# A change to a kernel

A Trainium2 kernel in Tile for eight cores. Each change is traced through the code before it is run; then its result is given, and at the end why.

## The inputs

From the reference program:

~~~python
D_MODEL = 1024
BATCH = 1
SEQ = 512
DEPTH = 1
DEC_BATCH = 1
DEC_SEQ = 1024
PAST_LEN = 128
HEAD_DIM = 64
N_HEADS = D_MODEL // HEAD_DIM
A_HEADS = N_HEADS // 2
A_KV_HEADS = 2
A_GROUP = A_HEADS // A_KV_HEADS
A_RADIUS = 128
B_HEADS = N_HEADS - A_HEADS
B_DILATIONS = ((128, 1), (512, 4), (2048, 16))
A_WIDTH = A_HEADS * HEAD_DIM
A_KV_WIDTH = A_KV_HEADS * HEAD_DIM
B_WIDTH = B_HEADS * HEAD_DIM
MIX_WIDTH = A_WIDTH + B_WIDTH
IN_WIDTH = A_WIDTH + 2 * A_KV_WIDTH + 3 * B_WIDTH
N_EXPERTS = 16
N_GROUPS = 4
EXPERTS_PER_GROUP = N_EXPERTS // N_GROUPS
TOP_K = 2
D_EXPERT = 256
D_SHARED = 256
DEEPNORM_ALPHA = (2 * DEPTH) ** 0.25
DEEPNORM_BETA = (8 * DEPTH) ** -0.25
LN_EPS = 1e-5
RMS_EPS = 1e-6
kernel_name = "hybrid_bidir_window_dilated_moe_encoder"
_drawn_inputs = setup_float32
def setup_float32(seed: int = 0) -> dict:
    key = jax.random.key(0)
    ks = jax.random.split(key, 22)
    nrm = jax.random.normal
    f32 = jnp.float32
    col_scale = jnp.concatenate([
        jnp.ones((A_WIDTH + A_KV_WIDTH,), f32),
        jnp.full((A_KV_WIDTH,), DEEPNORM_BETA, f32),
        jnp.ones((2 * B_WIDTH,), f32),
        jnp.full((B_WIDTH,), DEEPNORM_BETA, f32)])
    return {
        "x_prompt": nrm(ks[0], (BATCH, SEQ, D_MODEL), f32),
        "x_sample": nrm(ks[1], (DEC_BATCH, DEC_SEQ, D_MODEL), f32),
        "w_in": nrm(ks[2], (DEPTH, D_MODEL, IN_WIDTH), f32) * D_MODEL ** -0.5 * col_scale,
        "sink_a": nrm(ks[3], (DEPTH, A_HEADS), f32),
        "norm_a": 1.0 + 0.02 * nrm(ks[4], (DEPTH, A_WIDTH), f32),
        "norm_b": 1.0 + 0.02 * nrm(ks[5], (DEPTH, B_WIDTH), f32),
        "w_out": nrm(ks[6], (DEPTH, MIX_WIDTH, D_MODEL), f32) * MIX_WIDTH ** -0.5 * DEEPNORM_BETA,
        "ln1_g": 1.0 + 0.02 * nrm(ks[7], (DEPTH, D_MODEL), f32),
        "ln1_b": 0.02 * nrm(ks[8], (DEPTH, D_MODEL), f32),
        "w_router": nrm(ks[9], (D_MODEL, N_EXPERTS), f32) * D_MODEL ** -0.5,
        "router_bias": 0.01 * nrm(ks[10], (N_EXPERTS,), f32),
        "w_gate": nrm(ks[11], (DEPTH, N_EXPERTS, D_MODEL, D_EXPERT), f32) * D_MODEL ** -0.5,
        "w_up": nrm(ks[12], (DEPTH, N_EXPERTS, D_MODEL, D_EXPERT), f32) * D_MODEL ** -0.5,
        "w_down": nrm(ks[13], (DEPTH, N_EXPERTS, D_EXPERT, D_MODEL), f32) * D_EXPERT ** -0.5 * DEEPNORM_BETA,
        "ws_gate": nrm(ks[14], (DEPTH, D_MODEL, D_SHARED), f32) * D_MODEL ** -0.5,
        "ws_up": nrm(ks[15], (DEPTH, D_MODEL, D_SHARED), f32) * D_MODEL ** -0.5,
        "ws_down": nrm(ks[16], (DEPTH, D_SHARED, D_MODEL), f32) * D_SHARED ** -0.5 * DEEPNORM_BETA,
        "ln2_g": 1.0 + 0.02 * nrm(ks[17], (DEPTH, D_MODEL), f32),
        "ln2_b": 0.02 * nrm(ks[18], (DEPTH, D_MODEL), f32),
    }
def setup_float32(seed=0):
    import zlib
    import numpy as np
    out = dict(_drawn_inputs(seed))
    spreads = {}
    factors = {}
    for name, (base, spread) in spreads.items():
        noise = np.random.default_rng([zlib.crc32(name.encode()), seed]).standard_normal(out[name].shape)
        drawn = base * np.exp(spread * noise) if base else spread * noise
        out[name] = __import__('jax').numpy.asarray(drawn.astype(out[name].dtype))
    for name, factor in factors.items():
        out[name] = (out[name] * factor).astype(out[name].dtype)
    return out
def setup_inputs():
    return {k: jnp.asarray(v).astype(jnp.bfloat16) for k, v in setup_float32(0).items()}
~~~

## The kernel

This version passes the check below. Parts that the changes do not touch are left out, as marked.

~~~python
import contextlib
import ml_dtypes
import numpy as np
import concourse.bass as bass
from concourse import mybir
from concourse.replica_groups import get_cc_xor_peer_info
BF = mybir.dt.bfloat16
F32 = mybir.dt.float32
OP = mybir.AluOpType
AF = mybir.ActivationFunctionType
AX = mybir.AxisListType
ALL = ("core_a", "core_b", "hbm")
CAP = 48
# ... lines 14 to 68 left out
def strided(T, base, d, r, i0, n):
    return T[:, base + d * i0: base + d * (i0 + n)].rearrange("p (i r) -> p r i", r=d)[:, r, :]
def kernel(tc, ins, outs):
    nc = tc.nc
    pid = nc.partition_id()
    V, A, P, T = nc.vector, nc.scalar, nc.gpsimd, nc.tensor
# ... lines 75 to 79 left out
    def attention_true_max(cp, mixT, qT, kv, vk, V1, sink, ident):
        with tc.psum_pool(name="tmp", bufs=2) as pp, tc.sbuf_pool(name="tms", bufs=2, side="right") as sb:
            dist = sb.tile([128, 1920], F32, name="dist", bufs=1)
            nc.sync.dma_start(out=dist[:], in_=ds_d[0])
            slope = sb.tile([128, 2], F32, name="slope", bufs=1)
            nc.sync.dma_start(out=slope[:], in_=sl_d[bass.ds(pid, 1), :].partition_broadcast(128).rearrange("p a b -> p (a b)"))
            sinkf = sb.tile([128, 1], F32, name="sinkf", bufs=1)
            V.tensor_copy(out=sinkf[:], in_=sink[:])
            for hd in range(2):
                part = slice(64 * hd, 64 * hd + 64)
                keys = kv if hd == 0 else vk
                vals = slice(0, 64) if hd == 0 else slice(128, 192)
                bias = sb.tile([128, 1920], F32, name="bias", bufs=1)
                nc.sync.dma_start(out=bias[:], in_=ds_d[1 + hd])
                V.scalar_tensor_tensor(out=bias[:], in0=dist[:], scalar=slope[:, hd:hd + 1], in1=bias[:], op0=OP.mult, op1=OP.add)
                for seq in range(2):
                    base, L = 512 * seq, 512 * (seq + 1)
                    for qb in range(L // 128):
                        sm = sb.tile([128, 1024], F32, name="sm")
                        for c in range(0, L, 512):
                            ps = pp.tile([128, 512], F32, name="ps")
                            T.matmul(ps[:], qT[part, base + qb * 128:base + qb * 128 + 128], keys[part, base + c:base + c + 512], start=True, stop=True)
                            x = 896 - 128 * qb + c
                            V.scalar_tensor_tensor(out=sm[:, c:c + 512], in0=ps[:], scalar=0.125, in1=bias[:, x:x + 512], op0=OP.mult, op1=OP.add)
# ... lines 104 to 107 left out
                        V.tensor_scalar(out=st[:, 1:2], in0=st[:, 0:1], scalar1=-1.0, scalar2=None, op0=OP.mult)
                        A.activation(out=sm[:, 0:L], in_=sm[:, 0:L], func=AF.Exp, bias=st[:, 1:2], accum_out=st[:, 2:3])
                        if hd == 0:
                            A.activation(out=st[:, 3:4], in_=sinkf[:], func=AF.Exp, bias=st[:, 1:2])
                            V.tensor_tensor(out=st[:, 2:3], in0=st[:, 2:3], in1=st[:, 3:4], op=OP.add)
                        V.reciprocal(out=st[:, 2:3], in_=st[:, 2:3])
                        pn = sb.tile([128, 1024], BF, name="pn")
                        V.tensor_scalar(out=pn[:, 0:L], in0=sm[:, 0:L], scalar1=st[:, 2:3], scalar2=None, op0=OP.mult)
                        pt = pp.tile([128, 8, 128], BF, name="pt")
                        pT = sb.tile([128, 8, 128], BF, name="pT")
                        for k in range(L // 128):
                            T.transpose(pt[:, k], pn[:, k * 128:k * 128 + 128], ident)
                        V.tensor_copy(out=pT[:, 0:L // 128], in_=pt[:, 0:L // 128])
                        po = pp.tile([128, 128], F32, name="po")
                        for k in range(L // 128):
                            T.matmul(po[part], V1[:, base // 128 + k, vals], pT[:, k], start=(k == 0), stop=(k == L // 128 - 1))
                        j0 = 128 + 16 * qb if seq == 0 else 16 * qb
                        V.tensor_copy(out=mixT[part, :, j0:j0 + 16], in_=po[part].rearrange("p (j s) -> p s j", s=8))
    def body(slow, bad):
        A.preload_act_table_set("natural_log_exp_and_others")
        with tc.sbuf_pool(name="const", bufs=1) as cp:
            att_stack = contextlib.ExitStack()
            ap = att_stack.enter_context(tc.sbuf_pool(name="att", bufs=1, side="right"))
# ... lines 131 to 133 left out
            def wcols(c0):
                return w_in[0, :, bass.ds(c0, 64)].rearrange("(t p) c -> p t c", p=128)
# ... lines 136 to 143 left out
            hm = ap.tile([128, 1408], BF, name="hm")
            nc.sync.dma_start(out=cb[:], in_=cb_d[:, :])
            sink = cp.tile([128, 1], BF, name="sink")
# ... lines 147 to 154 left out
            nc.scalar.dma_start(out=sink[:], in_=ins["sink_a"][:, bass.ds(pid, 1)].partition_broadcast(128).rearrange("p a b -> p (a b)"))
            nc.sync.dma_start_transpose(out=xT[:, :, 512:1024], in_=xs[0, 0:512, :])
            nc.sync.dma_start(out=hm[:], in_=hm_d[bass.ds(pid, 1), :, :].rearrange("o p c -> (o p) c"))
            nc.sync.dma_start_transpose(out=xT[:, :, 1024:1536], in_=xs[0, 512:1024, :])
            g1T = cp.tile([128, 2, 8], BF, name="g1T")
            nc.sync.dma_start(out=g1T[:, 0], in_=ins["ln1_g"][0, :].rearrange("(t p) -> p t", p=128), allow_slow_non_contiguous=True)
            nc.sync.dma_start(out=g1T[:, 1], in_=ins["ln1_b"][0, :].rearrange("(t p) -> p t", p=128), allow_slow_non_contiguous=True)
            wr = cp.tile([128, 8, 16], BF, name="wr")
            nc.sync.dma_start(out=wr[:], in_=ins["w_router"][:, :].rearrange("(t p) e -> p t e", p=128))
            w_out = ins["w_out"]
            wor = cp.tile([128, 1024], BF, name="wor")
            nc.sync.dma_start(out=wor[0:64], in_=w_out[0, bass.ds(pid * 64, 64), :])
            nc.sync.dma_start(out=wor[64:128], in_=w_out[0, bass.ds(pid * 64 + 512, 64), :])
            ident = cb[:, 0:128]
# ... lines 169 to 177 left out
            nc.sync.dma_start(out=nrm[64:128, :], in_=ins["norm_b"][0, :].rearrange("(r p) -> p r", p=64), allow_slow_non_contiguous=True)
            rb = cp.tile([128, 16], BF, name="rb")
            nc.sync.dma_start(out=rb[:], in_=ins["router_bias"][:].partition_broadcast(128))
            held = []
            wo = cp.tile([128, 8, 1024], BF, name="wo")
            held.append(lambda: nc.sync.dma_start(out=wo[0:64], in_=w_out[0, 0:512, :].rearrange("(r p) c -> p r c", p=64)))
            held.append(lambda: nc.sync.dma_start(out=wo[64:128], in_=w_out[0, 512:1024, :].rearrange("(r p) c -> p r c", p=64)))
            wsg = cp.tile([128, 8, 256], BF, name="wsg")
            wsu = cp.tile([128, 8, 256], BF, name="wsu")
            wsgn = cp.tile([128, 8, 256], BF, name="wsgn")
            wsun = cp.tile([128, 8, 256], BF, name="wsun")
            held.append(lambda: nc.sync.dma_start(out=wsg[:], in_=ins["ws_gate"][0].rearrange("(t p) f -> p t f", p=128)))
            held.append(lambda: nc.sync.dma_start(out=wsu[:], in_=ins["ws_up"][0].rearrange("(t p) f -> p t f", p=128)))
            lnp = cp.tile([128, 4, 1024], BF, name="lnp")
            for i, nm in enumerate(["ln1_g", "ln1_b", "ln2_g", "ln2_b"]):
                held.append(lambda i=i, nm=nm: nc.sync.dma_start(out=lnp[:, i, :], in_=ins[nm][0, :].partition_broadcast(128)))
            lnq = cp.tile([128, 4, 512], BF, name="lnq")
            for i, nm in enumerate(["ln1_g", "ln1_b", "ln2_g", "ln2_b"]):
                for k in range(2):
                    held.append(lambda i=i, nm=nm, k=k: nc.sync.dma_start(out=lnq[64 * k:64 * k + 64, i, :], in_=ins[nm][0, 512 * k:512 * k + 512].partition_broadcast(64)))
            wsd = cp.tile([128, 2, 1024], BF, name="wsd")
            held.append(lambda: nc.sync.dma_start(out=wsd[:], in_=ins["ws_down"][0].rearrange("(t p) f -> p t f", p=128)))
            wg = cp.tile([128, 2, 8, 256], BF, name="wg")
            wu = cp.tile([128, 2, 8, 256], BF, name="wu")
# ... lines 202 to 208 stand in the diff
            ones = cp.tile([128, 512], BF, name="ones")
            V.memset(ones[:], 1.0)
            lzero = cp.tile([128, 128], BF, name="lzero")
# ... lines 212 to 219 stand in the diff
            g1f = cp.tile([128, 2, 8], F32, name="g1f")
            gal = cp.tile([128, 8], F32, name="gal")
            mixT = cp.tile([128, 8, 192], BF, name="mixT")
            mx = cp.tile([128, 8, 192], BF, name="mx")
            cs = cp.tile([128, 2, 16], F32, name="cs")
            wl = cp.tile([128, 2, 16], BF, name="wl")
            wlr = cp.tile([128, 8, 32], BF, name="wlr")
            wlr2 = cp.tile([128, 8, 32], BF, name="wlr2")
            def a2a(dst, src, pat, kind="rearrange"):
                with tc.collective(replica_groups=GROUPS, shared_outs=[dst], sems=1, **STREAM[slow]) as cc:
                    (recv,) = cc.sems
                    inc = cc.remote_dma_broadcast_einops(dst, src, remote_sem=recv, **{kind: pat})
                    cc.wait_inc(recv, inc, acquire=[dst])
            def a2a_pieces(steps, dst, pat):
                with tc.collective(replica_groups=GROUPS, shared_outs=dst, sems=len(steps), **STREAM[slow]) as cc:
                    sent = []
                    for recv, step in zip(cc.sems, steps):
                        to, src = step()
                        sent.append((recv, cc.remote_dma_broadcast_einops(to, src, remote_sem=recv, rearrange=pat), to))
                    for recv, inc, to in sent:
                        cc.wait_inc(recv, inc, acquire=[to])
            def gather(cc, recv, dst, src, stores):
                for arm in tc.SwitchCoreId([mybir.EngineType.Pool, mybir.EngineType.SP], n=256):
# ... lines 243 to 255 left out
            def transposes(dst, full, packed, ti):
                if ti == 0:
                    for t in range(8):
                        T.transpose(dst[:, t], full[:, t * 128:t * 128 + 128], ident)
                    return [(slice(4 * k, 4 * k + 4), dst[:, 4 * k:4 * k + 4]) for k in range(2)]
                for t in range(4):
                    T.transpose(dst[:, 2 * t:2 * t + 2].rearrange("p a n -> p (a n)"), packed[:, t * 128:t * 128 + 128], ident)
                return [(slice(4 * k, 4 * k + 4), dst[:].rearrange("p (t k) n -> p k t n", k=2)[:, k]) for k in range(2)]
            last_pv = []
            def keep_warm(pool, n, tag, after):
                w = pool.tile([128, 512], F32, name="warm", tag=tag)
                with tc.issue_after(after.ins):
                    for _ in range(n):
                        T.matmul(w[:], lzero[:], ones[:], start=True, stop=True)
            def hold(dma, ins):
                tc.add_manual_dep(dma.ins, ins.ins.name, mybir.DependencyInfo(mybir.DependencyClass.Sync, mybir.DependencyReason.DATA), reason="after the exchange")
            qT = ap.tile([128, 1536], BF, name="qT")
            vk = ap.tile([128, 1536], BF, name="vk")
            kv = ap.tile([128, 1536], BF, name="kv")
            kvs = ap.tile([128, 8, 192], BF, name="kvs")
            kvr = ap.tile([128, 8, 192], BF, name="kvr")
            V1 = ap.tile([128, 12, 192], BF, name="V1")
            V4 = ap.tile([128, 12, 128], BF, name="V4")
            P.memset(V1[:], 1.0)
            P.memset(V4[:], 1.0)
            lo_, hi_ = slice(0, 64), slice(64, 128)
            guard = cp.tile([128, 40], F32, name="guard")
            P.memset(guard[:], 0.0)
            slots = iter(range(39))
            def watch(rows):
                i = next(slots)
                return guard[rows, i:i + 1]
            def pin(op):
                return tc.keep_in_program_order(op)
            def mm(*args, **kw):
                return pin(T.matmul(*args, skip_group_check=True, **kw))
            attn = contextlib.ExitStack()
            accp = attn.enter_context(tc.psum_pool(name="accp", bufs=1))
            ep = attn.enter_context(tc.sbuf_pool(name="ep", bufs=4))
            pj = None
            def project(ch, g):
                c = slice(ch * 512, ch * 512 + 512)
                ps = pj.tile([128, 512], F32, name="proj", tag="pj")
                for t in range(8):
                    mm(ps[:], w2[:, t, g * 128:(g + 1) * 128], xT[:, t, c], start=(t == 0), stop=(t == 7))
                if g == 1:
                    pin(A.copy(out=vk[:, c], in_=ps[:]))
                else:
                    pin(V.tensor_copy(out=qT[:, c], in_=ps[:]))
            def key4(M, seq):
                if seq == 0:
                    return [strided(M, 0, 4, r, 0, 128) for r in range(4)]
                return [strided(M, 512, 4, r, kb * 128, 128) for r in range(4) for kb in range(2)]
            def tiles_of(M, lo, hi):
                return [M[:, i * 128:i * 128 + 128] for i in range(lo, hi)]
            def vtrans(dst, tiles, part):
                pst = pj.tile([128, 8, 64], BF, name="vtr", tag="pj")
                for i in range(len(tiles)):
                    pin(T.transpose(pst[:, i], tiles[i][part], ident[part, part]))
                pin(V.tensor_copy(out=dst, in_=pst[:, 0:len(tiles)]))
            def new_acc(init, tag):
                a = accp.tile([128, 512], F32, name="acc" + tag, tag=tag)
                mm(a[:], init[:], ones[:], start=True, stop=False)
                return a
            def pv(accs, lhsT, parr, q0, n):
                q = q0
                while q < q0 + n:
                    e = min(q0 + n, (q // 512 + 1) * 512)
                    last_pv[:] = [mm(accs[q // 512][:, q % 512:q % 512 + e - q], lhsT, parr[:, q - q0:e - q0], start=False, stop=False)]
                    q = e
            def finish(a, j0, c0, c1, num, den):
                n = c1 - c0
                den_sb = ep.tile([128, 1024], F32, name="den_sb", bufs=2)
                pin(A.activation(out=den_sb[num, 0:n], in_=a[den, c0:c1], func=AF.Ln))
                pin(A.activation(out=den_sb[num, 0:n], in_=den_sb[num, 0:n], func=AF.Exp, scale=-1.0, accum_out=watch(num)))
                pin(V.tensor_tensor(out=mixT[num, :, j0:j0 + n // 8], in0=a[num, c0:c1].rearrange("p (j s) -> p s j", s=8),
                                    in1=den_sb[num, 0:n].rearrange("p (j s) -> p s j", s=8), op=OP.mult))
            def softmax_part(s, a, b, masks):
                e = ep.tile([128, 1024], BF, name="e")
                p = ep.tile([128, 1024], BF, name="p")
                pin(A.activation(out=e[:, a:b], in_=s[:, a:b], func=AF.Exp, scale=0.125, accum_out=watch(slice(0, 128))))
                for c0, c1, m in masks:
                    pin(V.tensor_tensor(out=p[:, c0:c1], in0=e[:, c0:c1], in1=m, op=OP.mult))
                return p
            def band_b(sp, seq, kb0, n):
                base, L = 512 * seq, 512 * (seq + 1)
                s = sp.tile([128, 256 * n], F32, name="s")
                info = []
                for u in range(n):
                    kb = kb0 + u
                    lo, hi = max(0, kb * 128 - 64), min(L, kb * 128 + 192)
                    off = u * 256 + lo - (kb * 128 - 64)
                    info.append((kb, lo, hi, off))
                    mm(s[:, off:off + hi - lo], vk[hi_, base + kb * 128:base + kb * 128 + 128], qT[hi_, base + lo:base + hi], start=True, stop=True)
                a, b = info[0][3], info[-1][3] + info[-1][2] - info[-1][1]
                p = softmax_part(s, a, b, [(c, min(c - c % 512 + 512, b), hm[:, 384 + c % 512:384 + min(512, b - c + c % 512)]) for c in ([a] if b <= 512 else [a, 512])])
                def values(accs):
                    for kb, lo, hi, off in info:
                        pv(accs, V1[:, base // 128 + kb, 64:192], p[:, off:off + hi - lo], lo, hi - lo)
                return values
            def dilated_b(sp, seq, r0):
                k4 = key4(vk, seq)
                if seq == 0:
                    s = sp.tile([128, 512], F32, name="s")
                    for r in range(4):
                        mm(s[:, r * 128:r * 128 + 128], k4[r][hi_], strided(qT, 0, 4, r, 0, 128)[hi_], start=True, stop=True)
                    p = softmax_part(s, 0, 512, [(128 * r, 128 * r + 128, hm[:, 896:1024]) for r in range(4)])
                    def values(accs):
                        for r in range(4):
                            mm(strided(accs[0], 0, 4, r, 0, 128), V4[:, r, :], p[:, 128 * r:128 * r + 128], start=False, stop=False)
                    return values
                s = sp.tile([128, 1024], F32, name="s")
                for i in range(2):
                    for kb in range(2):
                        c = 512 * i + 256 * kb
                        mm(s[:, c:c + 256], k4[(r0 + i) * 2 + kb][hi_], strided(qT, 512, 4, r0 + i, 0, 256)[hi_], start=True, stop=True)
                p = softmax_part(s, 0, 1024, [(512 * i, 512 * i + 512, hm[:, 896:1408]) for i in range(2)])
                def values(accs):
                    for i in range(2):
                        for kb in range(2):
                            for bk in range(2):
# ... lines 377 to 399 stand in the diff
                        mm(w[:], lzero[:], ones[:], start=True, stop=True)
                warm(6)
                for ti, n in TOK:
                    pst = pj.tile([128, 8, n], BF, name="xot", tag="pj")
                    (t0, p0), (t1, p1) = transposes(pst, x0, x0p, ti)
                    V.tensor_copy(out=xoT[:, t0, ti * 128:ti * 128 + n], in_=p0)
                    A.copy(out=xoT[:, t1, ti * 128:ti * 128 + n], in_=p1)
                for g in range(2):
                    ps = pj.tile([128, 192], F32, name="kvp", tag="pj")
                    for t in range(8):
                        for k in range(2):
                            mm(ps[64 * k:64 * k + 64], wkv[:, t, 128 * k + 64 * g:128 * k + 64 * g + 64], xoT[:, t], start=(t == 0), stop=(t == 7))
                    src = ps[:].unsqueeze(1).to_broadcast([128, 4, 192])
                    if g == 0:
                        V.tensor_copy(out=kvs[:, 0:4], in_=src)
                    else:
                        A.copy(out=kvs[:, 4:8], in_=src)
                for i in range(3):
                    P.tensor_copy(out=kvr[:, 0, i:i + 1], in_=xT[:, 7, 512 * i + 511:512 * i + 512])
                a2a(kvr[:], kvs[:], "R p S t -> S p R t")
                got_kv = P.tensor_copy(out=kv[:, 0:512].rearrange("p (j c) -> p j c", c=8), in_=kvr[:, :, 128:192].rearrange("p c j -> p j c"))
                P.tensor_copy(out=kv[:, 512:1536].rearrange("p (j c) -> p j c", c=8), in_=kvr[:, :, 0:128].rearrange("p c j -> p j c"))
                for load in held[:2]:
# ... lines 423 to 435 stand in the diff
                vtrans(V4[:, 0:4, 64:128], key4(vk, 0), lo_)
                vtrans(V1[:, 0:4, 128:192], tiles_of(vk, 0, 4), lo_)
                if not slow:
                    accs = [new_acc(lzero, "a")]
                    todo = [band_b(sp, 0, 0, 2), band_b(sp, 0, 2, 2)]
                project(1, 1)
                if not slow:
                    todo.append(dilated_b(sp, 0, 0))
                    todo[0](accs)
                    todo[1](accs)
                project(1, 0)
                if not slow:
# ... lines 448 to 513 stand in the diff
            att_stack.close()
            gsum = cp.tile([128, 2], F32, name="gsum")
            V.tensor_reduce(out=gsum[:, 0:1], in_=guard[:], axis=AX.X, op=OP.add)
            V.tensor_scalar(out=gsum[:, 1:2], in0=gsum[:, 0:1], scalar1=1e13, scalar2=None, op0=OP.is_lt)
            a2a(mx[:], mixT[:], "R p S t -> S p R t")
            with tc.sbuf_pool(name="moe", bufs=1) as mp:
                zn0 = mp.tile([128, 1024], BF, name="zn0")
                zn1 = mp.tile([128, 512], BF, name="zn1")
                x1b = mp.tile([128, 1024], BF, name="x1b")
                x1p = mp.tile([128, 512], BF, name="x1p")
                x1T = mp.tile([128, 8, 192], BF, name="x1T")
                sc = mp.tile([128, 2, 16], F32, name="sc")
                def halves_of(z, ti):
                    return [z[:, 0], z[:, 1]] if ti == 0 else [z[:]]
                def moments(parts, mv, st=None):
                    done = st is not None
                    if not done:
                        st = mp.tile([128, 2, 6], F32, name="st", bufs=2)
                    for h, part in enumerate(parts):
                        if h or not done:
                            V.bn_stats(out=st[:, h], in_=part)
                    if len(parts) == 1:
                        P.tensor_copy(out=st[0:64, 1], in_=st[64:128, 0])
                        V.tensor_copy(out=st[64:128, 1], in_=st[0:64, 0])
                    V.bn_aggr(out=mv, in_=st[:])
                def rsqrt_of(mv, rs, nm):
                    A.activation(out=rs, in_=mv[:, :, 1], func=AF.Ln, bias=eps[:, 1:2])
                    A.activation(out=rs, in_=rs, func=AF.Exp, scale=-0.5)
                    V.scalar_tensor_tensor(out=nm, in0=mv[:, :, 0], scalar=-1.0, in1=rs, op0=OP.mult, op1=OP.mult)
                def weigh(zn, prm, g, b, out, hs_, eng):
                    eng.tensor_tensor(out=out[:, hs_], in0=zn[:, hs_], in1=prm[:, g, hs_], op=OP.mult)
                    eng.tensor_tensor(out=out[:, hs_], in0=out[:, hs_], in1=prm[:, b, hs_], op=OP.add)
                def layer_norm2(parts, out, st=None):
                    mv = mp.tile([128, 1, 2], F32, name="mv", bufs=2)
                    rs = mp.tile([128, 2], F32, name="rs", bufs=2)
                    zn = mp.tile([128, 1024], BF, name="zn", bufs=2)
                    moments(parts, mv[:, 0], st)
                    rsqrt_of(mv, rs[:, 0:1], rs[:, 1:2])
                    for h, part in enumerate(parts):
                        hs_ = slice(h * 512, h * 512 + 512)
                        A.activation(out=zn[:, hs_], in_=part, func=AF.Identity, scale=rs[:, 0:1], bias=rs[:, 1:2])
                        weigh(zn, lnp if len(parts) == 2 else lnq, 2, 3, out, hs_, V)
                        yield hs_
                def both_halves(z, lhsT, rhs0, rhs1, start, stop):
                    T.matmul(z[0:64], lhsT, rhs0, start=start, stop=stop, skip_group_check=True)
                    return T.matmul(z[64:128], lhsT, rhs1, start=start, stop=stop, skip_group_check=True)
# ... lines 560 to 566 left out
                S = mp.tile([128, 2, 2, 8, CAP], BF, name="S")
# ... lines 568 to 570 left out
                if slow:
                    zacc = [mp.tile([128, 512], F32, name="zacc%d" % i) for i in range(3)]
                def build_s(e, rd):
                    for ti in range(2):
                        V.tensor_tensor(
                            out=S[:, e, ti], in0=iota1[:, rd * CAP:rd * CAP + CAP].unsqueeze(1).to_broadcast([128, 8, CAP]),
                            in1=pm1[:, ti].rearrange("p (s e) -> p s e", e=2)[:, :, e:e + 1].to_broadcast([128, 8, CAP]), op=OP.is_equal)
                silus = []
                def swiglu(out, pg, pu, shape):
                    t = mp.tile([128] + shape, BF, name="sw%d" % shape[-1], bufs=2)
                    silus.append(A.activation(out=t[:], in_=pg, func=AF.Silu))
                    V.tensor_tensor(out=out, in0=t[:], in1=pu, op=OP.mult)
# ... lines 583 to 588 left out
                def shared_weights(pool, last):
                    P.tensor_tensor(out=wsgn[:], in0=wsg[:], in1=g1f[:, 0].unsqueeze(2).to_broadcast([128, 8, 256]), op=OP.mult)
                    P.tensor_tensor(out=wsun[:], in0=wsu[:], in1=gal[:].unsqueeze(2).to_broadcast([128, 8, 256]), op=OP.mult)
                    pb = pool.tile([128, 2, 2], F32, name="pb", tag="z1")
                    with after(last):
                        for k, w in enumerate((wsg, wsu)):
                            for ft in range(2):
                                for t in range(8):
                                    T.matmul(pb[:, k, ft:ft + 1], w[:, t, ft * 128:ft * 128 + 128], g1T[:, 1, t:t + 1], start=(t == 0), stop=(t == 7))
                    return pb
                sbias = mp.tile([128, 2, 2], F32, name="sbias")
                def shared_transposes(pool):
                    for ti, n in TOK:
                        xtp = pool.tile([128, 8, n], BF, name="xtp", tag="z%d" % ti)
                        for t, part in transposes(xtp, zn0, zn1, ti):
                            last = A.copy(out=x1T[:, t, ti * 128:ti * 128 + n], in_=part)
                    with after(last):
                        A.preload_act_table_set("silu_and_others")
                def shared_expert(pool, ft):
                    pgu = pool.tile([128, 2, 192], F32, name="pgu", tag=("z2", "z0")[ft])
                    for k, w in enumerate((wsgn, wsun)):
                        for t in range(8):
                            T.matmul(pgu[:, k], w[:, t, ft * 128:ft * 128 + 128], x1T[:, t], start=(t == 0), stop=(t == 7))
                    return pgu
                def shared_gate(pgu, ft):
                    sw = mp.tile([128, 192], BF, name="sw", bufs=2)
                    A.activation(out=sw[:], in_=pgu[:, 0], func=AF.Silu, bias=sbias[:, 0, ft:ft + 1])
                    V.scalar_tensor_tensor(out=hs[:, ft], in0=pgu[:, 1], scalar=sbias[:, 1, ft:ft + 1], in1=sw[:], op0=OP.add, op1=OP.mult)
                shared_pool = contextlib.ExitStack()
                shp = shared_pool.enter_context(tc.psum_pool(name="shp", bufs=1))
                with tc.psum_pool(name="zp", bufs=1) as zp:
# ... lines 620 to 622 left out
                    first = V.tensor_tensor(out=sq[:, 0:5], in0=mx[:, 0:5], in1=mx[:, 0:5], op=OP.mult)
                    for e in range(2):
                        for w, src, pat in ((wg, "w_gate", "(t p) f -> p t f"), (wu, "w_up", "(t p) f -> p t f"), (wd, "w_down", "(t p) f -> p t f")):
                            hold(nc.sync.dma_start(out=w[:, e], in_=ins[src][0, e].rearrange(pat, p=128)), first)
                    A.activation(out=sq[:, 5:8], in_=mx[:, 5:8], func=AF.Square)
                    for h in range(2):
                        T.matmul(zps[0][:, h], ident, x0[:, h * 512:h * 512 + 512], start=True, stop=False, skip_group_check=True)
                    T.matmul(zps[1][:], ident, x0p[:], start=True, stop=False, skip_group_check=True)
                    T.matmul(lgt[:].rearrange("p t k e -> p (t k e)"), lzero[:], ones[:, 0:64], start=True, stop=False, skip_group_check=True)
                    for t in range(8):
                        T.matmul(lg[0], xoT[:, t, 0:128], rw[:, :, t], start=False, stop=False, skip_group_check=True)
                        both_halves(lg[1], xoT[:, t, 128:192], rw[:, :, t], rw[:, :, t], False, False)
                    ms = zp.tile([128, 512], F32, name="ms", tag="ms")
                    for r in range(8):
                        last_ms = T.matmul(ms[:, 0:192], bd, sq[:, r], start=(r == 0), stop=(r == 7))
                    A.activation(out=rstd[:], in_=ms[:, 0:192], func=AF.Ln, bias=eps[:, 0:1])
                    A.activation(out=rstd[:], in_=rstd[:], func=AF.Exp, scale=-0.5)
                    for r in range(8):
                        V.scalar_tensor_tensor(out=mxn[:, r], in0=mx[:, r], scalar=nrmf[:, r:r + 1], in1=rstd[:], op0=OP.mult, op1=OP.mult)
                    keep_warm(shp, 5, "z0", last_ms)
                    for r in range(8):
                        l = mxn[:, r, 0:128]
                        for h in range(2):
                            T.matmul(zps[0][:, h], l, wo[:, r, h * 512:h * 512 + 512], start=False, stop=(r == 7), skip_group_check=True)
                        T.matmul(lg[0], l, wlr2[:, r], start=False, stop=(r == 7), skip_group_check=True)
                    for r in range(8):
                        l = mxn[:, r, 128:192]
                        both_halves(zps[1], l, wo[:, r, 0:512], wo[:, r, 512:1024], False, r == 7)
                        last_z = both_halves(lg[1], l, wlr2[:, r], wlr2[:, r], False, r == 7)
                    keep_warm(shp, 12, "z0", last_z)
# ... lines 653 to 659 left out
                    V.tensor_reduce(out=l1[:], in_=lgt[:].rearrange("p t k e -> p t e k"), axis=AX.X, op=OP.add)
# ... lines 661 to 696 left out
                    cmpg, eqg, _ = rank_parts(gs[:], 2, "g", V)
# ... lines 698 to 846 left out
                                py = yp.tile([128, 512], F32, name="py")
# ... lines 848 to 886 left out
~~~

## The check

Each version is built for the chip and then run in the instruction-level simulator with its race detector on. The run must end, and the outputs must be finite and agree with the reference within bounds. A version can fail by a data race, a semaphore race, a deadlock, NaN or inf, wrong values, a read of memory that it has not written, or a refusal by the build. The simulator fills memory that was never written with NaN and refuses most reads of bytes that still belong to an earlier tile. Tile gives a tile its slot at its first write; tiles of one tag take their slots in the order in which the code first writes them, while other ready work may be reordered; a deadlock over slots is found when the kernel is built. The race detector takes semaphore waits and drains, with what follows from them, as order. Queue order serves between TensorE's matmuls and transposes, except in the row-tile case below; on another engine it does not order a compute instruction's write after an earlier compute instruction's read, whatever the distance. It also counts as data races, when nothing orders them, two engines on one PSUM bank and 32-partition quadrant, reads included; two matmuls from different row tiles of one tiling mode into one bank and quadrant; and two Pool instructions in which different Q7 cores both read or both write the same 16 partitions, the cores being counted from each operand's start partition. A wait on an engine's compute instruction covers its earlier compute instructions. Most reads of SBUF or PSUM bytes last written under another tensor's name are refused, padding included.

## Change 1, to the kernel above

~~~diff
--- before.py
+++ after.py
@@ -202,7 +202,6 @@
             wd = cp.tile([128, 2, 2, 1024], BF, name="wd")
             nrmf = cp.tile([128, 8], F32, name="nrmf")
             esink = cp.tile([128, 1], F32, name="esink")
-            A.activation(out=esink[:], in_=sink[:], func=AF.Exp)
             eps = cp.tile([128, 2], F32, name="eps")
             P.memset(eps[:, 1:2], 1e-5 / ALPHA ** 2)
             P.memset(eps[:, 0:1], 1e-6)
@@ -212,8 +211,6 @@
             V.memset(lzero[:], 0.0)
             lsink = cp.tile([128, 128], BF, name="lsink")
             V.memset(lsink[:], 0.0)
-            V.tensor_copy(out=lsink[0:1, 64:128], in_=esink[0:1, :].to_broadcast([1, 64]))
-            V.tensor_tensor(out=lsink[32:33, 64:128], in0=esink[32:33, :].to_broadcast([1, 64]), in1=lsink[0:1, 64:128], op=OP.subtract)
             rw32 = cp.tile([128, 2, 8, 16], F32, name="rw32")
             rwu = cp.tile([128, 2, 2, 8, 16], BF, name="rwu")
             rw = cp.tile([128, 2, 8, 16], BF, name="rw")
@@ -377,23 +374,49 @@
                                 c = 512 * i + 256 * kb + 128 * bk
                                 mm(strided(accs[bk], 0, 4, r0 + i, 0, 128), V4[:, 4 + (r0 + i) * 2 + kb, :], p[:, c:c + 128], start=False, stop=False)
                 return values
-            def band_a(sp, seq, kb0):
+            def band_a(sp, seq, kb0, n):
                 base, nkb = 512 * seq, 4 * (seq + 1)
-                s = sp.tile([128, 1024], F32, name="s")
+                s = sp.tile([128, 512 * n], F32, name="s")
                 info = []
-                for u in range(2):
+                for u in range(n):
                     kb = kb0 + u
                     lo, hi = max(0, kb - 1) * 128, min(nkb, kb + 2) * 128
                     off = 128 + 384 * u + lo - (kb - 1) * 128
                     info.append((kb, lo, hi, off))
                     mm(s[:, off:off + hi - lo], kv[lo_, base + kb * 128:base + kb * 128 + 128], qT[lo_, base + lo:base + hi], start=True, stop=True)
-                a, b = info[0][3], info[1][3] + info[1][2] - info[1][1]
-                p = softmax_part(s, a, b, [(a, 512, hm[:, a - 128:384]), (512, b, hm[:, 0:b - 512])])
+                a, b = info[0][3], info[-1][3] + info[-1][2] - info[-1][1]
+                p = softmax_part(s, a, b, [(a, min(b, 512), hm[:, a - 128:min(b, 512) - 128])] + ([(512, b, hm[:, 0:b - 512])] if n == 2 else []))
                 def values(accs):
                     for kb, lo, hi, off in info:
                         pv(accs, V1[:, base // 128 + kb, 0:128], p[:, off:off + hi - lo], lo, hi - lo)
                 return values
-            with tc.psum_pool(name="pj", bufs=3) as pj, tc.psum_pool(name="sp", bufs=2) as sp:
+            woT = ap.tile([128, 8, 128], BF, name="woT")
+            def router_wo():
+                pst = pj.tile([128, 8, 128], BF, name="wot", tag="pj")
+                for t in range(8):
+                    pin(T.transpose(pst[:, t], wor[:, t * 128:t * 128 + 128], ident))
+                pin(V.tensor_copy(out=woT[:], in_=pst[:]))
+            def router_sums():
+                pc = pj.tile([128, 2, 16], F32, name="pc", tag="pj")
+                for t in range(8):
+                    for k in range(2):
+                        mm(pc[:], ones[:, 0:128], rwu[:, k, :, t], start=(t + k == 0), stop=(t + k == 8))
+                pin(V.tensor_copy(out=cs[:], in_=pc[:]))
+                pin(V.scalar_tensor_tensor(out=rw32[:, 0], in0=cs[:, 0].unsqueeze(1).to_broadcast([128, 8, 16]), scalar=-1.0 / 1024, in1=rw32[:, 0], op0=OP.mult, op1=OP.add))
+                pin(V.tensor_copy(out=rw[:, 0], in_=rw32[:, 0]))
+                pin(V.tensor_tensor(out=rw[:, 1], in0=rw32[:, 0], in1=rw[:, 0], op=OP.subtract))
+            def router_rows():
+                pw = pj.tile([128, 16], F32, name="pw", tag="pj")
+                for t in range(8):
+                    for k in range(2):
+                        mm(pw[:], woT[:, t], rw[:, k, t], start=(t + k == 0), stop=(t + k == 8))
+                pin(V.tensor_copy(out=wl[:, 0], in_=pw[:]))
+                pin(V.tensor_tensor(out=wl[:, 1], in0=pw[:], in1=wl[:, 0], op=OP.subtract))
+                a2a(wlr[:], wl[:].rearrange("p a e -> p (a e)"), "R p c -> S p R c", "repeat")
+                arrived = P.tensor_copy(out=wlr2[:], in_=wlr[:])
+                for load in held[2:]:
+                    hold(load(), arrived)
+            with tc.psum_pool(name="pj", bufs=2) as pj, tc.psum_pool(name="sp", bufs=2) as sp:
                 def warm(n):
                     w = pj.tile([128, 512], F32, name="warm", tag="pj")
                     for _ in range(n):
@@ -423,13 +446,8 @@
                     hold(load(), got_kv)
                 with tc.issue_after(got_kv.ins):
                     P.tensor_scalar(out=nrmf[:], in0=nrm[:], scalar1=1.0 / ALPHA, scalar2=None, op0=OP.mult)
-                    for i in range(2):
-                        P.tensor_tensor(out=rw32[:, i], in0=wr[:], in1=g1T[:, i].unsqueeze(2).to_broadcast([128, 8, 16]), op=OP.mult)
-                    P.tensor_copy(out=rwu[:, 0], in_=rw32[:])
-                    P.tensor_tensor(out=rwu[:, 1], in0=rw32[:], in1=rwu[:, 0], op=OP.subtract)
                     P.tensor_copy(out=g1f[:], in_=g1T[:])
                     P.tensor_scalar(out=gal[:], in0=g1f[:, 0], scalar1=1.0 / ALPHA, scalar2=None, op0=OP.mult)
-                    P.tensor_copy(out=guard[:, 39:40], in_=esink[:])
                 warm(3)
                 project(0, 1)
                 project(0, 0)
@@ -448,66 +466,61 @@
                     todo[2](accs)
                     finish(accs[0], 128, 0, 512, hi_, lo_)
                 vtrans(V1[:, 4:8, 128:192], tiles_of(vk, 4, 8), lo_)
+                pin(A.activation(out=esink[:], in_=sink[:], func=AF.Exp))
+                P.tensor_copy(out=guard[:, 39:40], in_=esink[:])
+                pin(V.tensor_copy(out=lsink[0:1, 64:128], in_=esink[0:1, :].to_broadcast([1, 64])))
+                pin(V.tensor_tensor(out=lsink[32:33, 64:128], in0=esink[32:33, :].to_broadcast([1, 64]), in1=lsink[0:1, 64:128], op=OP.subtract))
+                for i in range(2):
+                    pin(V.tensor_tensor(out=rw32[:, i], in0=wr[:], in1=g1T[:, i].unsqueeze(2).to_broadcast([128, 8, 16]), op=OP.mult))
+                pin(V.tensor_copy(out=rwu[:, 0], in_=rw32[:]))
+                pin(V.tensor_tensor(out=rwu[:, 1], in0=rw32[:], in1=rwu[:, 0], op=OP.subtract))
+                router_wo()
                 project(2, 1)
+                router_sums()
+                vtrans(V1[:, 0:4, 0:64], tiles_of(kv, 0, 4), hi_)
+                if not slow:
+                    todo = [band_a(sp, 0, 0, 1), band_a(sp, 0, 1, 1)]
+                    acc_a = [new_acc(lsink, "a")]
                 project(2, 0)
+                if not slow:
+                    todo[0](acc_a)
+                    todo.append(band_a(sp, 0, 2, 1))
+                    todo[1](acc_a)
+                    todo.append(band_a(sp, 0, 3, 1))
+                router_rows()
                 vtrans(V1[:, 8:12, 128:192], tiles_of(vk, 8, 12), lo_)
                 vtrans(V4[:, 4:12, 64:128], key4(vk, 1), lo_)
-            woT = ap.tile([128, 8, 128], BF, name="woT")
-            def router_wo():
-                pst = pj.tile([128, 8, 128], BF, name="wot", tag="pj")
-                for t in range(8):
-                    pin(T.transpose(pst[:, t], wor[:, t * 128:t * 128 + 128], ident))
-                pin(V.tensor_copy(out=woT[:], in_=pst[:]))
-            def router_sums():
-                pc = pj.tile([128, 2, 16], F32, name="pc", tag="pj")
-                for t in range(8):
-                    for k in range(2):
-                        mm(pc[:], ones[:, 0:128], rwu[:, k, :, t], start=(t + k == 0), stop=(t + k == 8))
-                V.tensor_copy(out=cs[:], in_=pc[:])
-                V.scalar_tensor_tensor(out=rw32[:, 0], in0=cs[:, 0].unsqueeze(1).to_broadcast([128, 8, 16]), scalar=-1.0 / 1024, in1=rw32[:, 0], op0=OP.mult, op1=OP.add)
-                V.tensor_copy(out=rw[:, 0], in_=rw32[:, 0])
-                V.tensor_tensor(out=rw[:, 1], in0=rw32[:, 0], in1=rw[:, 0], op=OP.subtract)
-            def router_rows():
-                pw = pj.tile([128, 16], F32, name="pw", tag="pj")
-                for t in range(8):
-                    for k in range(2):
-                        mm(pw[:], woT[:, t], rw[:, k, t], start=(t + k == 0), stop=(t + k == 8))
-                V.tensor_copy(out=wl[:, 0], in_=pw[:])
-                V.tensor_tensor(out=wl[:, 1], in0=pw[:], in1=wl[:, 0], op=OP.subtract)
-                a2a(wlr[:], wl[:].rearrange("p a e -> p (a e)"), "R p c -> S p R c", "repeat")
-                arrived = P.tensor_copy(out=wlr2[:], in_=wlr[:])
-                for load in held[2:]:
-                    hold(load(), arrived)
-            with tc.psum_pool(name="pj1", bufs=1) as pj, tc.psum_pool(name="sp2", bufs=2) as sp:
-                beside = {1: lambda: router_wo(), 2: lambda: vtrans(V1[:, 0:4, 0:64], tiles_of(kv, 0, 4), hi_),
-                          3: lambda: vtrans(V1[:, 4:12, 0:64], tiles_of(kv, 4, 12), hi_), 5: lambda: router_sums(), 7: lambda: router_rows()}
-                accs = {}
-                def accumulators(key):
-                    if key not in accs:
-                        accs[key] = [new_acc(lzero if key == "b1" else lsink, tag) for tag in (["a"] if key == "a0" else ["b0", "b1"])]
-                    return accs[key]
-                units = [("b1", lambda: band_b(sp, 1, 0, 4), []), ("b1", lambda: band_b(sp, 1, 4, 4), []),
-                         ("b1", lambda: dilated_b(sp, 1, 0), []), ("b1", lambda: dilated_b(sp, 1, 2), [(0, 0, 0, 512), (1, 64, 0, 512)]),
-                         ("a0", lambda: band_a(sp, 0, 0), []), ("a0", lambda: band_a(sp, 0, 2), [(0, 128, 0, 512)]),
-                         ("a1", lambda: band_a(sp, 1, 0), []), ("a1", lambda: band_a(sp, 1, 2), []),
-                         ("a1", lambda: band_a(sp, 1, 4), [(0, 0, 0, 512)]), ("a1", lambda: band_a(sp, 1, 6), [(1, 64, 0, 512)])]
-                values, ends = [], []
-                for i in range(len(units) + 2):
-                    if not slow:
+                if not slow:
+                    todo[2](acc_a)
+                    todo[3](acc_a)
+                vtrans(V1[:, 4:12, 0:64], tiles_of(kv, 4, 12), hi_)
+            with tc.psum_pool(name="sp2", bufs=2) as sp:
+                if not slow:
+                    acc_b, acc_c = [], []
+                    def opened(accs, init, tags):
+                        while len(accs) < len(tags):
+                            accs.append(new_acc(init, tags[len(accs)]))
+                        return accs
+                    units = [(lambda: band_b(sp, 1, 0, 4), "b", []), (lambda: band_b(sp, 1, 4, 4), "b", []),
+                             (lambda: dilated_b(sp, 1, 0), "b", []), (lambda: dilated_b(sp, 1, 2), "b", [0, 1]),
+                             (lambda: band_a(sp, 1, 0, 2), "c", []), (lambda: band_a(sp, 1, 2, 2), "c", []),
+                             (lambda: band_a(sp, 1, 4, 2), "c", [0]), (lambda: band_a(sp, 1, 6, 2), "c", [1])]
+                    values, ends = [], [(acc_a[0], 128, 0, 512, lo_, hi_)]
+                    for i in range(len(units) + 2):
                         if i < len(units):
-                            values.append(units[i][1]())
+                            values.append(units[i][0]())
                         if ends:
                             finish(*ends.pop(0))
                         if i >= 2:
-                            key, _, end = units[i - 2]
-                            values[i - 2](accumulators(key))
-                            ends += [(accs[key][k], j0, c0, c1) + ((hi_, lo_) if key == "b1" else (lo_, hi_)) for k, j0, c0, c1 in end]
-                    if i in beside:
-                        beside[i]()
-                for args in ends:
-                    finish(*args)
-                if not slow:
-                    keep_warm(pj, 4, "pj", last_pv[-1])
+                            _, head, end = units[i - 2]
+                            accs = opened(acc_b, lzero, ["b0", "b1"]) if head == "b" else opened(acc_c, lsink, ["c", "a"])
+                            values[i - 2](accs)
+                            ends += [(accs[k], 64 * k, 0, 512) + ((hi_, lo_) if head == "b" else (lo_, hi_)) for k in end]
+                    for args in ends:
+                        finish(*args)
+                    warm_tile = sp.tile([128, 1024], F32, name="warm", tag="s")
+                    for i in range(4):
+                        mm(warm_tile[:, 0:512], lzero[:], ones[:], start=True, stop=True)
             attn.close()
             if slow:
                 attention_true_max(cp, mixT, qT, kv, vk, V1, sink, ident)
~~~

### Trace

1. Hunks in order.
 - 202/212: removes the early `esink` Exp and the two early `lsink` row writes.
 - 377: `band_a` gains `n`; `s` becomes `[128, 512 * n]`. `woT`, `router_wo`, `router_sums` and `router_rows` move up, and more V instructions are pinned. `pj` falls from 3 slots to 2.
 - 423: removes the Pool work on `rw32`, `rwu` and `guard[:, 39:40]`.
 - 448: puts that work on A, V and P after `vtrans(V1[:, 4:8, 128:192] ...)`. Runs head A of sequence 0 in the first pool block. Replaces `pj1` and the `units` table. The accumulator tags become a, b0, b1, c, and the closing warm matmuls use tag `s`.

2. Do the PSUM banks fit? `accp` has bufs=1 and four tags of 512 fp32, so 4 banks. In the first block `pj` holds at most 2 KiB per tile (`wot` is 8·128·2 = 2048 bytes, `warm` 512·4 = 2048), so 2 banks. `sp` there holds `band_b` with n=2 (512 columns), `dilated_b` with seq 0 (512) and `band_a` with n=1 (512), so 2 banks. The sum is 8. In the second block `sp2` has two slots of `[128, 1024]`, 4 banks, and 4+4 = 8. `warm_tile` names tag `s`, the tag of `name="s"`, and has the same size, so it adds nothing. In the slow body `attn.close()` comes before the `tmp` pool. Eight of eight banks, exactly full.

3. Is `band_a` with n=1 right?
 - kb=0: lo=0, hi=256, off=128+0+128=256, b=512; mask `hm[:, 128:384]`.
 - kb=1: lo=0, hi=384, off=128, b=512; mask `hm[:, 0:384]`.
 - kb=2: lo=128, hi=512, off=128, b=512; the same mask.
 - kb=3: lo=256, hi=512, off=128+256-256=128, b=384; mask `hm[:, 0:256]`.
 Offset 128 corresponds to the start of query block kb-1 and mask column 0 in each trip. All columns stay inside one bank. With n=2 and kb0=0, a=256, the first part ends at 512 and the second starts at 128+384=512, which gives the old mask pair. For kb0=6 in seq 1, kb=7 has lo=768, hi=1024, off=512+768-768=512 and b=768; `hm[:, 0:256]` again. The shapes of `in0` and `in1` agree every time.

4. Who writes the bytes that head A reads before its first read? `kv` comes from `got_kv` and the next Pool copy. `qT` chunk 0 comes from `project(0, 0)`. `V1[:, 0:4, 0:64]` comes from `vtrans(V1[:, 0:4, 0:64], tiles_of(kv, 0, 4), hi_)`, standing before `todo[0](acc_a)`. Columns 64:128 stay 1.0 from `P.memset(V1[:], 1.0)`. For seq 1, kb 0..7 reads `V1` blocks 4..11, written by `vtrans(V1[:, 4:12, 0:64], ...)` at the end of the first block. All written first.

5. Is `lsink` ready for `new_acc(lsink, "a")`? `V.memset(lsink[:], 0.0)` stands early. Rows 0 and 32 are written by the pinned V pair after the pinned Exp, ahead of the first `new_acc(lsink, ...)`. `guard[:, 39:40]` is copied after `esink` is written and after `P.memset(guard[:], 0.0)`; the reduction of `guard` is later. The slow attention uses `sink` itself, not `esink`.

6. The `lsink[32:33]` subtract reads partitions 32 and 0, different quadrants. Could it hang with its new neighbour, the `rw32` multiply? By the Trainium skill's Vector engine page, the hang needs a later instruction that was not held. The subtract's first SBUF input starts in quadrant 1; the next multiply's inputs start in quadrant 0, so it is held until the subtract ends. That clause cannot be met.

7. Do the accumulator slots turn over?
 - Tag a, first tile: opened in the sequence 0 B phase, read by `finish(accs[0], 128, 0, 512, hi_, lo_)`.
 - Second: `acc_a`, written after that finish, read by `finish` at i=0 of the second block through `ends`.
 - Third: `acc_c[1]`, opened at i=6, when unit 4 is the first "c".
 Every release precedes the next first write in the text. Tags b0 and b1 open at i=2 and c at i=6, once each. No slot waits on later work.

8. The unit loop: at i=5 unit 3 adds both B ends, popped at i=6 and 7. At i=8 unit 6 adds end 0, popped at i=9. Unit 7 adds end 1 at i=9, finished after the loop. `opened` uses the passed list, and `finish` gets `accs[k]` of the current head. Unit 6 covers kb 4 and 5, queries 384..895; unit 7 covers kb 6 and 7, from 640. Is accumulator 0 complete when unit 6 ends? Queries below 512 need keys up to kb 4, so yes. Columns written are 0:64, 64:128 and, from `acc_a`, 128:192 on `lo_`; the same on `hi_`. `mixT` is fully covered.

9. Rotation of `s`, `e`, `p`: `s` is read by one Exp and freed. In the first block at most three `p` tiles are live of four; in the second, values run two units behind, again three. `pj` with 2 slots: each tile (`xot`, `kvp`, `proj`, `vtr`, `wot`, `pc`, `pw`) is consumed by a V or A copy before a later tile of the tag depends on it. `router_rows` reads `pw` twice, both directly after its matmuls. `warm` has no reader and frees after its writes. The cut to two slots costs overlap only.

10. Router operands: `rw32[:, i]` is `[128, 8, 16]`, and `wr` and the broadcast `g1T` match; V may read and write them in SBUF. `rwu[:, 0]` and `rwu[:, 1]` precede `router_sums`, which then overwrites `rw32[:, 0]` after the `rwu` reads by V. `rw` is complete in `router_sums` before `router_rows`, and `woT` in `router_wo`. The later `wl` exchange still stands between the `kv` and `mx` exchanges, and `held[2:]` still follows `arrived`. The functions resolve `pj` when called, inside the block that binds it.

11. Row tiles: could `lo_` and `hi_` matmuls meet in one bank? Each `s` or `vtr` tile uses one part only, and a slot changes owner after an Exp or V copy that waits for the matmuls. Accumulator matmuls contract over all 128 partitions. Guard slots: 15 softmax parts plus 6 finishes is 21 of 39. No conflict in the printed lines.

12. Weighing: no fault was found. The riskiest new access is `acc_a` on tag a, whose reuse is closed by `finish(accs[0], 128, 0, 512, hi_, lo_)` before it and `ends = [(acc_a[0], ...)]` after it. What remains is the exact eight-bank fit and scheduling around the left-out lines. The forecast is that the version passes.

Verdict before the run: it passes the check (chance of passing: 86 in 100).

### Result

The version passed the check.

## Why change 1 passed

A near version read memory that it had not written, or went out of bounds:

~~~text
concourse.bass_interp.WorkerFailure: Worker process crashed during simulation: 3 (exit code 1), 4 (exit code 1), 8 (exit code 1)
Worker 3 raised RuntimeError: Attempt to read data for sbuf tensor esink_161 (id: 34) accessed memory that's uninitialized
(The other workers' errors are in this exception's `raised`, and on stderr.)
~~~

From that version to this one:

~~~diff
--- before.py
+++ after.py
@@ -449,5 +449,4 @@
                     P.tensor_copy(out=g1f[:], in_=g1T[:])
                     P.tensor_scalar(out=gal[:], in0=g1f[:, 0], scalar1=1.0 / ALPHA, scalar2=None, op0=OP.mult)
-                    P.tensor_copy(out=guard[:, 39:40], in_=esink[:])
                 warm(3)
                 project(0, 1)
@@ -469,4 +468,5 @@
                 vtrans(V1[:, 4:8, 128:192], tiles_of(vk, 4, 8), lo_)
                 pin(A.activation(out=esink[:], in_=sink[:], func=AF.Exp))
+                P.tensor_copy(out=guard[:, 39:40], in_=esink[:])
                 pin(V.tensor_copy(out=lsink[0:1, 64:128], in_=esink[0:1, :].to_broadcast([1, 64])))
                 pin(V.tensor_tensor(out=lsink[32:33, 64:128], in0=esink[32:33, :].to_broadcast([1, 64]), in1=lsink[0:1, 64:128], op=OP.subtract))
~~~

Moving the `esink` Exp later is where the near version broke. The old line right after `esink`'s allocation, `A.activation(out=esink[:], in_=sink[:], func=AF.Exp)`, is gone. The write now stands after `vtrans(V1[:, 4:8, 128:192], tiles_of(vk, 4, 8), lo_)`, so every reader has to stand after it too.

The near version left `P.tensor_copy(out=guard[:, 39:40], in_=esink[:])` in the `got_kv` block, ahead of the Exp in the code. Tile derives a read-after-write dependency from the accesses already traced. A read traced before any write has no writer to wait for, so Pool's copy set out to read bytes that nothing had filled, and the simulator refused the read. The message says so: "Attempt to read data for sbuf tensor esink_161 (id: 34) accessed memory that's uninitialized". The message does not name the instruction; the copy is the only line that differs, so the tie is firm.

Here the copy follows the Exp, and so do both `lsink` row writes, which stand before `new_acc(lsink, "a")`. `guard` is still zeroed first by `P.memset(guard[:], 0.0)` and summed only after `att_stack.close()`.

The rule that memory must be written before it is read comes from the check; the ordering by traced accesses is Tile's. Running the near version on a chip: not run.

The trace in hindsight. Step 5 decided it: "`guard[:, 39:40]` is copied after `esink` is written" is the fact whose reverse broke the near version. Step 12 ranked `acc_a` on tag a as riskiest instead, but the `esink` order had been closed. Recounted: eight banks in each block (4+2+2 and 4+4), 7+8=15 softmax parts and 6 finishes, so 21 guard slots, and the end pops at i=0, 6, 7 and 9. The pass settles, for the build and the simulator, the exact bank fit and the slot turnover of tag a. Step 9's remark on lost overlap stays not run, since no timing is given.

To carry over. When a tile's only write is moved later in a Tile kernel, list every reader of that tile, including small copies on other engines into a guard column, and check that each stands after the write in the code.
